# A change to a kernel

A Trainium2 kernel in raw Bass. Each change is traced through the code before it is run; then its result is given, and at the end why.

## The inputs

From the reference program:

~~~python
D_MODEL = 2048
BATCH = 1
SEQ = 256
DEPTH = 2
GRID_W = 64
CTX_LEN = 256
D_MLSTM = D_MODEL // 2
N_MLSTM_HEADS = 4
MLSTM_HEAD_DIM = D_MLSTM // N_MLSTM_HEADS
MLSTM_CHUNK = 64
QK_CONV = 3
N_DIR = 2
D_POOL = D_MODEL - D_MLSTM
POOL_WINDOWS = (2, 4, 8, 16)
N_POOL_GROUPS = len(POOL_WINDOWS)
POOL_GROUP_DIM = D_POOL // N_POOL_GROUPS
N_GATE = 2 * N_DIR * N_MLSTM_HEADS
N_IN_EVEN = 5 * D_MLSTM + N_GATE + 2 * D_POOL
EVEN_SPLITS = (D_MLSTM, 2 * D_MLSTM, 3 * D_MLSTM, 4 * D_MLSTM, 5 * D_MLSTM,
               5 * D_MLSTM + N_GATE, 5 * D_MLSTM + N_GATE + D_POOL)
D_SGU = D_MODEL
N_SGU_HEADS = 8
SGU_HEAD_DIM = D_SGU // N_SGU_HEADS
SGU_CHUNK = 128
N_IN_ODD = 3 * D_SGU
N_EVEN = (DEPTH + 1) // 2
N_ODD = DEPTH // 2
DEEPNORM_ALPHA = (2.0 * DEPTH) ** 0.25
DEEPNORM_BETA = (8.0 * DEPTH) ** -0.25
LN_EPS = 1e-5
DEPTH_2 = 1
PLE_DIM = 256
RMS_EPS = 1e-6
N_HEADS = 16
QK_NOPE_DIM = 128
QK_ROPE_DIM = 64
V_HEAD_DIM = 128
QK_HEAD_DIM = QK_NOPE_DIM + QK_ROPE_DIM
def setup_inputs(seed=0):
    out = dict(first_inputs(seed))
    for name, value in second_inputs(seed + 1).items():
        if name != "x":
            out[name + "_2"] = value
    return out
def setup_inputs(seed=0):
    import zlib
    import numpy as np
    out = dict(_drawn_inputs(seed))
    spreads = {}
    factors = {'ctx': 2.855,
     'conv_qk': 2.719,
     'b_igate': 64.0,
     'mh_norm_g': 5.963,
     'pool_scale': 4.221,
     'sgu_ln_g': 4.774,
     'sgu_ln_b': 7.933,
     'b_sp': 3.501,
     'b_gate_2': 8.0,
     'q_norm_2': 4.816,
     'kv_norm_2': 3.941,
     'b_rg_a_2': 64.0,
     'b_rg_x_2': 64.0,
     'ple_norm_2': 26.025,
     'conv_b_2': 5.63,
     'ffn_norm_2': 2.923}
    for name, (base, spread) in spreads.items():
        noise = np.random.default_rng([zlib.crc32(name.encode()), seed]).standard_normal(out[name].shape)
        drawn = base * np.exp(spread * noise) if base else spread * noise
        out[name] = __import__('jax').numpy.asarray(drawn.astype(out[name].dtype))
    for name, factor in factors.items():
        out[name] = (out[name] * factor).astype(out[name].dtype)
    return out
~~~

## The kernel

This version passes the check below. Parts that the changes do not touch are left out, as marked.

~~~python
from contextlib import ExitStack
import numpy as np
import concourse.bass as bass
from concourse import mybir
F32 = mybir.dt.float32
F32R = mybir.dt.float32r
U32 = mybir.dt.uint32
F16 = mybir.dt.float16
ALU = mybir.AluOpType
ACT = mybir.ActivationFunctionType
AX = mybir.AxisListType.X
P = 128
T = 256
D = 2048
KC = D // P
RING = 4
UNIT = 2048
NBUF = 4
HALF = UNIT // 2
TILES = 4
NH = 4
ALPHA = 4.0 ** 0.25
LN_EPS = 1e-5
# ... lines 24 to 31 left out
TG = 8
GR = 4
# ... lines 34 to 107 left out
        s.u0, s.n0, s.p0, s.t0, s.td, s.ta = u, n, p, t, td, ta
        s.npi, s.ppi = pattern.count("N"), pattern.count("P")
# ... lines 110 to 123 left out
PLAN, N_UNITS, N_SPLIT = plan()
# ... lines 125 to 130 left out
def program(nc, A, out):
    with ExitStack() as ctx:
# ... lines 133 to 141 left out
        hb = [fixed(f"unit_hi{i}", [P, HALF], F32R) for i in range(NBUF)]
        lb = [fixed(f"unit_lo{i}", [P, HALF], F32R) for i in range(NBUF)]
# ... lines 144 to 156 left out
        def zone(name, kb, shape, dt=F32):
            off = z0 + int(kb * KB)
            assert off + int(np.prod(shape[1:])) * 4 <= nc.sbuf_usable_end, (name, off)
            return place(name, shape, dt, off)
        bank = [ctx.enter_context(nc.psum_tensor(f"bank{i}", [P, 512], F32)) for i in range(8)]
        sems = {}
        def S(name):
            if name not in sems:
                sems[name] = ctx.enter_context(nc.semaphore(name))
            return sems[name]
        slot_loaded = [S(f"slot_loaded{i}") for i in range(RING)]
        hi_done, lo_done, half_done = S("hi_done"), S("lo_done"), S("half_done")
        plain_done = S("plain_done")
        tile_free = {"D": S("tile_free_dve"), "A": S("tile_free_act")}
        def V(name, i=0, n=1):
            return vec[:, VOFF[name] + i:VOFF[name] + i + n]
# ... lines 173 to 175 left out
        ident, ones = C("ident"), C("ones")
        def bc(ap, n):
            return ap.unsqueeze(1).to_broadcast([ap.shape[0], n, ap.shape[1]])
        def flat(ap):
            return ap.rearrange("p a b -> p (a b)")
        xl = [zone("xl_hi", 0, [P, KC, T], F32R), zone("xl_lo", 16, [P, KC, T], F32R)]
# ... lines 182 to 185 left out
        vv = zone("v0", 82, [P, 4, NH, 257])
        qq = zone("q0", 98.0625, [P, 8, T])
        vst = zone("vstage", 66, [P, 4, 2, T])
        gi = zone("gate_i", 98, [64, 512])
        gf = zone("gate_f", 100, [64, 512])
        gt = zone("gate_t", 102, [64, 512])
# ... lines 192 to 210 stand in the diff
        ch = zone("cond_parts", 110, [P, KC, 4], F32R)
        acc = zone("ada_acc", 110.25, [P, D])
        acc3 = zone("ada_acc3", 66, [P, D])
        acc4 = zone("ada_acc4", 98, [P, D])
        acc5 = zone("ada_acc5", 32, [P, D])
        accs = {"out0": acc3, "v1": acc4, "z1": acc5}
# ... lines 217 to 250 left out
        W = zone("peer_w", 32, [P, I2, T])
# ... lines 252 to 285 left out
        def _(sp):
            sp.dma_start(cond[:], A["cond"]).then_inc(S("cond_in"), 16)
            def release(s, pos, it):
                if s.pattern[pos] == "N":
                    n = s.n0 + s.pattern[:pos].count("N")
                    sp.wait_ge(lo_done, 2 * (n + it * s.npi) + 2)
                else:
                    p = s.p0 + s.pattern[:pos].count("P")
                    sp.wait_ge(plain_done, p + it * s.ppi + 1)
# ... lines 295 to 316 left out
            for g in range(NG):
                sp.wait_ge(S("final"), g + 1)
                sp.dma_start(out[:, g * GR:(g + 1) * GR, :], h[:, g * GR:(g + 1) * GR, :]).then_inc(S("out_done"), 16)
            sp.wait_ge(S("out_done"), 16 * NG)
        def iterations(eng, s, body, mid=None, peel=0):
# ... lines 322 to 333 left out
        def _(pool):
# ... lines 335 to 342 left out
            pool.wait_ge(lo_done, 2 * NFIRST)
            for s in ORDER[1:]:
                if s.npi:
                    def body(it, last):
                        for j in range(s.npi):
# ... lines 348 to 351 left out
                            for f in range(2):
                                b = (2 * (s.n0 + j) + f) % NBUF
                                pool.wait_ge(hi_done, 2 * n + f + 1)
                                pool.tensor_tensor(lb[b][:], ring[slot][:, f * HALF:(f + 1) * HALF],
                                                   hb[b][:].bitcast(F32), ALU.subtract).then_inc(lo_done, 1)
# ... lines 357 to 364 left out
        def _(pe):
# ... lines 366 to 372 left out
            def n_unit(s, movs, per_tile, it, j):
                n_tiles = s.tiles // len(movs)
                n = s.n0 + j + it * s.npi
                for f in range(2):
                    b = (2 * (s.n0 + j) + f) % NBUF
                    pe.wait_ge(lo_done, 2 * n + f + 1)
                    for i in range(8 * f, min(8 * f + 8, n_tiles * per_tile)):
# ... lines 380 to 383 left out
                        if k == 0:
                            pe.wait_ge(tile_free[s.eng], s.base + tile[-1] + 1 + it * (s.npi * s.tiles))
                        for w, x in ((hb, 0), (hb, 1), (lb, 0)):
                            for m, mv in enumerate(movs):
                                mm = pe.matmul(bank[(s.t0 + tile[m]) % TILES][:, 0:T],
                                               w[b][:, (i % 8) * P:(i % 8 + 1) * P], mv[x][:, k, :],
                                               start=(k == 0 and w is hb and x == 0),
                                               stop=(k == per_tile - 1 and w is lb))
                    mm.then_inc(half_done, 1)
            def ada_sum(b):
                name, n = (("v", 8), ("k", 16), ("up", 4), ("out0", 8), ("v1", 8), ("z1", 8))[b]
                pe.wait_ge(plain_done, PLAN[name].p0 + n)
                a = accs.get(name, acc)
                for c in range(KC):
# ... lines 398 to 408 stand in the diff
                    for pos, kind in enumerate(s.pattern):
                        if kind == "P":
                            continue
                        n_unit(s, movs, per_tile, it, j)
                        if extra is not None:
                            extra(it, j)
                        j += 1
                iterations(pe, s, body, mid, 1 if name in SPLITS else 0)
# ... lines 417 to 421 left out
            def feature_sum(src, dst, ready, value, done):
                n = src.shape[1]
                for k in range(n):
                    if k % GR == 0 and (k == 0 or n == KC):
                        pe.wait_ge(S(ready), value + k // GR)
                    mm = pe.matmul(dst, ones, src[:, k, :], start=(k == 0), stop=(k == n - 1))
                mm.then_inc(S(done), 1)
            def acc_sum(dst, value, done):
                pe.wait_ge(S("h_acc"), value)
                pe.matmul(dst, ones, hacc[:], start=True, stop=True).then_inc(S(done), 1)
            def ada_unit(n, g, i):
                b = i // 4
                rows = bank[4 + b]
                if i % 4 == 0 and g:
                    pe.wait_ge(S("ada_rows"), 2 * (g - 1) + b + 1)
                for f in range(2):
                    u = (2 * n + f) % NBUF
                    pe.wait_ge(lo_done, 2 * n + f + 1)
# ... lines 440 to 445 left out
                    mm.then_inc(half_done, 1)
# ... lines 447 to 456 left out
            def both_sets(dst, w, b, i, mvs, k, first, last):
                for w_, x in ((w[0], 0), (w[0], 1), (w[1], 0)):
                    for m, mv in enumerate(mvs):
                        mm = pe.matmul(dst[:, m * T:(m + 1) * T], w_[b][:, (i % 8) * P:(i % 8 + 1) * P], mv[x][:, k, :],
                                       start=(first and w_ is w[0] and x == 0 and m == 0), stop=(last and w_ is w[1]),
                                       skip_group_check=True)
# ... lines 463 to 465 left out
            for n, (kind, g, i) in enumerate(FIRST):
# ... lines 467 to 473 left out
                for f in range(2):
                    b = (2 * n + f) % NBUF
                    pe.wait_ge(lo_done, 2 * n + f + 1)
# ... lines 477 to 479 left out
                    mm.then_inc(half_done, 1)
            n = PLAN["gates"].n0
            for f in range(2):
                b = (2 * n + f) % NBUF
                pe.wait_ge(lo_done, 2 * n + f + 1)
                for i in range(8 * f, 8 * f + 8):
                    mm = both_sets(bank[7], (hb, lb), b, i, (xl, xc), i, i == 0, i == KC - 1)
                mm.then_inc(half_done, 1)
            sv = PLAN["v"]
            def v_transposes(i):
                if i < 4:
                    pe.wait_ge(S("v_lead"), 2 * (i + 1))
                else:
                    pe.wait_ge(tile_free["D"], TILES + sv.td + 2 * (i - 3))
# ... lines 494 to 503 left out
            for d in range(2):
                for t in range(4):
                    mm = pe.matmul(bank[5][:, (d * 4 + t) * 4:(d * 4 + t) * 4 + 4],
                                   gi[:, t * P:(t + 1) * P], ident[0:64, 32 * d:32 * d + 4],
                                   start=True, stop=True, skip_group_check=True)
            mm.then_inc(S("gate_cols"), 1)
            run("k", [xl, xc], extra=lambda it, j: v_transposes(j + 5) if j < 3 else None)
            ada_sum(1)
            pe.wait_ge(S("rows_ready"), 1)
            for d in range(2):
                for t in range(2):
                    at_ = 32 + (d * 2 + t) * 4
                    mm = pe.matmul(bank[5][:, at_:at_ + 4], erow[:, t * P:(t + 1) * P],
# ... lines 517 to 524 stand in the diff
            pe.wait_ge(S("mod_ready"), NG + 1)
            for i in range(2 * NH):
                pick = ident[0:64, 32 * (i % 2) + i // 2:32 * (i % 2) + i // 2 + 1].to_broadcast([64, P])
                mm = pe.matmul(bank[4 + i // 2][:, (i % 2) * T:(i % 2 + 1) * T], pick, mrow[:], start=True, stop=True,
                               skip_group_check=True)
                if i % 2:
                    mm.then_inc(S("bc_done"), 1)
            w = slot_wait("poolw")
            pe.wait_ge(S("pooled"), 1)
            pe.wait_ge(tile_free["A"], TILES + PLAN["poolw"].ta)
            pe.wait_ge(tile_free["D"], TILES + PLAN["poolw"].td)
# ... lines 536 to 542 left out
            mm.then_inc(plain_done, 1)
            def scores(hd):
                if hd >= 1:
                    pe.wait_ge(S("probs_ready"), 2 * hd)
                for t in range(4):
                    for c in range(2):
                        mm = pe.matmul(bank[5 + t // 2][:, (t % 2) * T:(t % 2 + 1) * T],
                                       kk[:, 2 * hd + c, t * P:(t + 1) * P], qq[:, 2 * hd + c, :],
                                       start=(c == 0), stop=(c == 1), skip_group_check=True)
                mm.then_inc(S("scores_done"), 1)
            def prob_value(i):
                hd, d = i // 2, i % 2
                pe.wait_ge(S("probs_ready"), i + 1)
                if i >= 2:
                    pe.wait_ge(S("h_half") if d == 0 else S("h_tok"), hd)
                for c in range(2):
                    tiles = ([0, 1, 2], [0, 1, 2, 3])[c] if d == 0 else ([0, 1, 3, 2], [0, 1, 3])[c]
                    for n, t in enumerate(tiles):
                        mm = pe.matmul(bank[2 * (i % 2) + c][:, 0:257], pt[i % 2][:, t, c * P:(c + 1) * P], vv[:, t, hd, :],
# ... lines 562 to 600 stand in the diff
            run("v1", [xl])
            acc_sum(bank[5][:, 0:T], 2, "lnv_sum")
            feature_sum(sq1, bank[6][:, 0:T], "lnv_in", 1, "lnv_sum")
            run("u1", [xl], mid=(1, lambda: ada_sum(4)))
            pe.wait_ge(S("v1_norm"), NG)
# ... lines 606 to 653 left out
            def between_q(it, j):
                if 1 <= j <= 4:
                    for i in (2 * j - 2, 2 * j - 1):
                        pe.wait_ge(tile_free["D"], TILES + PLAN["uq"].td + i + 1)
# ... lines 658 to 662 left out
            pe.wait_ge(tile_free["D"], TILES + PLAN["ao"].td)
# ... lines 664 to 680 left out
            def att_values(hd):
# ... lines 682 to 686 left out
                pe.matmul(bank[5 + hd % 2][:, P:T], vt2[:, 1, hd * P:(hd + 1) * P], ptt[hd % 2][:, T:T + P],
                          start=False, stop=True, skip_group_check=True).then_inc(S("att_o"), 1)
# ... lines 689 to 700 left out
            pe.wait_ge(tile_free["D"], TILES + PLAN["rg"].td)
            for c in range(KC):
# ... lines 703 to 705 left out
                ma = pe.matmul(b[:, 0:T], wa[:, c * P:(c + 1) * P], xcv[:, c, :], start=True, stop=True,
                               skip_group_check=True)
                mx_ = pe.matmul(b[:, T:2 * T], wx[:, c * P:(c + 1) * P], xcv[:, c, :], start=True, stop=True,
                                skip_group_check=True)
# ... lines 710 to 722 left out
            pe.wait_ge(tile_free["D"], TILES + PLAN["sk"].td)
# ... lines 724 to 738 left out
            for r in range(2):
# ... lines 740 to 758 left out
                pe.wait_ge(tile_free["A"], TILES + s.ta)
                pe.wait_ge(S("g_used"), (r + 1) * (T // TG) + 2)
                def body(it, first, r=r, s=s):
                    for j in range(4):
                        n = s.n0 + j + it * 4
                        pe.wait_ge(S("wr_ready"), r * I2 + j + 1 + it * 4)
                        for f in range(2):
# ... lines 766 to 774 left out
                            mm.then_inc(half_done, 1)
# ... lines 776 to 784 left out
        def _(act):
            def hi(n, place):
                slot, loads, n_static = place
                act.wait_ge(slot_loaded[slot], 16 * loads)
                for f in range(2):
                    b = (2 * n_static + f) % NBUF
                    act.wait_ge(half_done, 2 * n + f + 1)
                    act.activation(hb[b][:], ring[slot][:, f * HALF:(f + 1) * HALF], ACT.Copy).then_inc(hi_done, 1)
            def ahead(s, j, it, last):
                L = len(s.pattern)
                n = s.n0 + j + 1 + it * s.npi
                if j + 1 < s.npi:
                    u = s.u0 + s.npos[j + 1]
                    hi(n, (u % RING, u // RING + 1 + it * (L // RING), s.n0 + j + 1))
                elif not last:
                    u = s.u0 + s.npos[0]
                    hi(n, (u % RING, u // RING + 1 + (it + 1) * (L // RING), s.n0 + s.npi))
                else:
                    u = first_n_after(s)
                    if u is not None :
                        hi(n, (u % RING, u // RING + 1, s.n0 + s.npi * s.iters))
            def by_group(dst, src, func, ready, before, done):
                for g in range(NG):
                    act.wait_ge(S(ready), before + g + 1)
                    act.activation(flat(dst[:, g * GR:(g + 1) * GR, :]), flat(src[:, g * GR:(g + 1) * GR, :]), func
                                   ).then_inc(S(done), 1)
            roots = [0]
            def root(ap):
                roots[0] += 1
                act.preload_act_table(ACT.Sqrt)
                act.wait_ge(S("var_ready"), roots[0])
                act.activation(ap, ap, ACT.Sqrt).then_inc(S("root_done"), 1)
            def run(name, evac=None, first=(), mid=None, table=None):
                s = PLAN[name]
                if table is not None:
                    act.preload_act_table(table)
                def body(it, last):
                    for j in range(s.npi):
                        ahead(s, j, it, last)
                        if evac is not None:
                            act.wait_ge(half_done, NBUF + 2 * (s.n0 + j + it * s.npi) + 2)
                            i = j + it * s.npi
                            evac(i, bank[(s.t0 + j) % TILES][:, 0:T]).then_inc(tile_free["A"], 1)
                        if first and isinstance(it, int) and it == 0 and j < len(first):
                            first[j]()
                iterations(act, s, body, mid, 1 if first else 0)
            def at_chunk(t, i):
                if isinstance(i, int):
                    return t[:, i, :]
                return t[:, bass.ds(i, 1), :].rearrange("p a t -> p (a t)")
            act.wait_ge(S("cond_in"), 16)
            act.activation(flat(cond[:]), flat(cond[:]), ACT.Silu).then_inc(S("cond_ready"), 1)
            act.wait_ge(S("cond_ready"), 1)
            act.activation(ch[:, :, 0:2], cond[:], ACT.Copy).then_inc(S("cond_ready"), 1)
            act.wait_ge(S("init"), 1)
            s0 = PLAN["first"]
            def ada_row(b):
                act.activation(arow[:, b, :], bank[4 + b][0:4, :], ACT.Copy).then_inc(S("ada_rows"), 1)
# ... lines 843 to 847 left out
            for n in range(NFIRST + 1):
                for g in range(NG):
                    for b in range(2):
                        end = FIRST.index(("A", g, 4 * b + 3))
                        if n == end + 2:
                            act.wait_ge(half_done, NBUF + 2 * end + 2)
# ... lines 854 to 866 left out
            act.activation(gw[:], gt[:], ACT.Exp, scale=-1.0).then_inc(S("gate_exp"), 1)
            run("v")
            act.wait_ge(S("gate_rows"), 2)
            act.activation(erow[:], erow[:], ACT.Exp, scale=-1.0).then_inc(S("rows_ready"), 1)
            def alpha_x(i):
                if i:
                    act.wait_ge(S("h1_ready"), 1)
                act.activation(flat(h[:]), flat(h[:]), ACT.Copy, scale=ALPHA).then_inc(S(f"ax{i}"), 1)
            run("k", first=(lambda: alpha_x(0),))
            run("q")
            act.wait_ge(tile_free["D"], TILES + PLAN["q"].td)
# ... lines 878 to 893 stand in the diff
                    act.wait_ge(S("num_done"), i - 1)
                for t in range(4):
                    ins = act.activation(pt[i % 2][:, t, :], mb[:, i, :], ACT.Exp, scale=-1.0,
                                         bias=acol[:, d, t, hd:hd + 1])
# ... lines 898 to 922 stand in the diff
            by_group(xl[0], tx, ACT.Copy, "xm1_tmp", 0, "xm1_hi")
            run("v1", first=(lambda: alpha_x(1),))
            by_group(sq1, vf, ACT.Square, "lnv_c", 0, "lnv_in")
            root(rstd[:])
            run("u1", lambda i, ps: act.activation(at_chunk(uu, i), ps, ACT.Copy))
            run("z1", lambda i, ps: act.activation(at_chunk(zz, i), ps, ACT.Silu), table=ACT.Silu)
            by_group(yh[0], uu, ACT.Copy, "y1", 0, "y1_hi")
            run("out1")
            by_group(sq0, h, ACT.Square, "ln1_c", 0, "ln1_in")
# ... lines 932 to 940 left out
            def c_square(i, a, b, dst):
                act.wait_ge(S("c_evac"), i)
                act.activation(flat(csq[:, dst:dst + b - a, :]), flat(cr[:, a:b, :]), ACT.Square).then_inc(S("csq"), 1)
            def c_hi(i, a, b, dst):
                act.wait_ge(S("c_norm"), i)
                act.activation(flat(cn[0][:, dst:dst + b - a, :]), flat(cr[:, a:b, :]), ACT.Copy).then_inc(S("cn_hi"), 1)
# ... lines 947 to 954 left out
            def o_hi(hd):
                act.wait_ge(S("att_o"), hd + 1)
                act.activation(oh[0][:, hd, :], bank[5 + hd % 2][:, 0:T], ACT.Copy).then_inc(S("o_hi"), 1)
# ... lines 958 to 970 left out
            act.activation(lam_s[:], lam_s[:], ACT.Exp, scale=-1.0).then_inc(S("lam_exp"), 1)
            for c in range(KC):
                if c < KC - 1:
                    act.wait_ge(S("rg_done"), c + 1)
                else:
                    act.wait_ge(plain_done, PLAN["rg"].p0 + 2)
                b = bank[5 + c % 2]
                act.activation(xr[:, c, :], b[:, 0:T], ACT.Sigmoid, bias=V("b_ra", c)).then_inc(S("rg_r"), 1)
                if c >= 2:
                    act.wait_ge(S("ix_used"), c - 1)
                act.activation(rw[:, c % 2, :], b[:, T:2 * T], ACT.Sigmoid, bias=V("b_rx", c)).then_inc(S("rg_used"), 1)
            def decay():
                act.wait_ge(S("la_ready"), 1)
                act.activation(flat(xr[:]), flat(la[:]), ACT.Exp).then_inc(S("a_ready"), 1)
            def tanh():
                act.wait_ge(S("a_ready"), 1)
                act.activation(flat(la[:]), flat(la[:]), ACT.Tanh).then_inc(S("a_ready"), 1)
            def mult_root():
                act.wait_ge(S("m2_ready"), 1)
                act.activation(flat(la[:]), flat(la[:]), ACT.Sqrt).then_inc(S("mult_ready"), 1)
# ... lines 991 to 996 left out
            run("yr", lambda i, ps: act.activation(at_chunk(yr, i), ps, ACT.Gelu_apprx_tanh),
                table=ACT.Gelu_apprx_tanh)
            act.wait_ge(S("scanned"), 1)
            run("gr", lambda i, ps: act.activation(at_chunk(xr, i), ps, ACT.Sigmoid, bias=gate_bias(16 + i)),
                table=ACT.Sigmoid)
# ... lines 1002 to 1007 left out
            def gate_exp():
                act.wait_ge(S("topk_done"), 1)
                act.activation(flat(bv[:].rearrange("p t h k -> p t (h k)")),
                               flat(bv[:].rearrange("p t h k -> p t (h k)")), ACT.Exp).then_inc(S("gate_e"), 1)
                act.preload_act_table(ACT.Gelu_apprx_tanh)
            for r in range(2):
# ... lines 1014 to 1016 left out
                def u_body(it, last, r=r, s=s):
                    for j in range(4):
                        ahead(s, j, it, last)
                        act.wait_ge(half_done, NBUF + 2 * (s.n0 + j + it * 4) + 2)
                        act.activation(at_chunk(W, j + it * 4), bank[(s.t0 + j) % TILES][:, 0:T],
                                       ACT.Gelu_apprx_tanh).then_inc(tile_free["A"], 1)
# ... lines 1023 to 1025 left out
                def v_body(it, last, r=r, s=s):
                    for j in range(4):
                        act.wait_ge(half_done, NBUF + 2 * (s.n0 + j + it * 4) - 2)
# ... lines 1029 to 1042 left out
        def _(dve):
            seq_sem = S("dve_seq")
            seq = [0, 0]
            def go(ins):
                seq[0] += 1
                return ins.then_inc(seq_sem, 1)
            def sync():
                dve.wait_ge(seq_sem, seq[1] + seq[0])
# ... lines 1051 to 1066 left out
            def ada(s, j, it):
# ... lines 1068 to 1089 left out
            def run(name, evac, per=0, after=None):
                s = PLAN[name]
                def body(it):
                    for j in range(s.npi):
                        ada(s, j, it)
                        for tl in range(s.tiles):
                            f = 1
                            if s.tiles > 2 or name == "uq":
                                f = ((tl + 1) * PER_TILE[name] - 1) // 8
                            if tl == 0 or s.tiles > 2 or name == "uq":
                                dve.wait_ge(half_done, NBUF + 2 * (s.n0 + j + it * s.npi) + f + 1)
                            i = j * s.tiles + tl + it * (s.npi * s.tiles)
                            evac(i, bank[(s.t0 + j * s.tiles + tl) % TILES][:, 0:T], j * s.tiles + tl
                                 ).then_inc(tile_free["D"], 1)
                        if after is not None and j in after:
                            after[j]()
                loop(s.iters, per, body)
# ... lines 1107 to 1159 left out
                dve.wait_ge(tile_free["D"], TILES + s.td + i)
# ... lines 1161 to 1163 left out
                dve.wait_ge(tile_free["D"], TILES + s.td + i)
# ... lines 1165 to 1167 left out
                dve.wait_ge(tile_free["D"], TILES + s.td + s.npi * s.iters * s.tiles)
                event("h_acc")
            def event(name):
                sync()
                dve.memset(tick[:], 0.0).then_inc(S(name), 1)
                dve.wait_ge(S(name), events.setdefault(name, 0) + 1)
                events[name] += 1
            events = {}
            for i, (sem_, n) in enumerate(((half_done, NBUF), (tile_free["D"], TILES), (tile_free["A"], TILES),
                                           (S("v_tok"), 1), (S("g_done"), 2), (S("g_used"), 2),
                                           (S("init"), 1))):
# ... lines 1179 to 1181 left out
            def modulated(g):
# ... lines 1183 to 1185 left out
                for b, first, one in ((0, 16, 1.0), (1, 0, 0.0)):
                    cols = bank[6][:, 16 * b:16 * b + 16].rearrange("p (c s) -> p c s", s=4)
# ... lines 1188 to 1219 left out
            dve.wait_ge(half_done, NBUF + 2 * s.n0 + 2)
            for m in range(2):
# ... lines 1222 to 1225 left out
                dve.tensor_copy(gf[:, a:a + T], ps[64:128, 0:T]).then_inc(tile_free["D"], 1)
            dve.wait_ge(tile_free["D"], TILES + 2)
# ... lines 1228 to 1235 left out
            def v_step(j):
                if j >= 1:
                    ada(sv, j, 0)
                dve.wait_ge(half_done, NBUF + 2 * (sv.n0 + j) + 2)
                for m in range(2):
                    dve.tensor_copy(vst[:, j, m, :], bank[(sv.t0 + 2 * j + m) % TILES][:, 0:T]
                                    ).then_inc(tile_free["D"], 1)
# ... lines 1243 to 1280 left out
            def k_body(it):
                for j in range(s.npi):
                    ada(s, j, it)
                    dve.wait_ge(half_done, NBUF + 2 * (s.n0 + j + it * s.npi) + 2)
                    for m in range(2):
                        conv3("conv_k", kk, it * s.npi + j, bank[(s.t0 + 2 * j + m) % TILES][:, 0:T], T - m * T
                              ).then_inc(tile_free["D"], 1)
# ... lines 1288 to 1297 left out
            dve.wait_ge(half_done, NBUF + 2 * PLAN["q"].n0)
            go(dve.memset(upad[:], 0.0)); sync()
            run("up", lambda i, ps, _: dve.tensor_copy(
                at(upad, i).rearrange("p (r c) -> p r c", r=4)[:, :, PAD:PAD + ROW],
                ps.rearrange("p (r c) -> p r c", r=4)))
            dve.wait_ge(tile_free["D"], TILES + PLAN["zp"].td)
# ... lines 1304 to 1311 left out
            for g in range(4):
# ... lines 1313 to 1319 left out
                go(dve.tensor_tensor(oth[:, :, 0:ROW], res[:, :, PAD:PAD + ROW],
                                     bc(C("invcnt", g * ROW, (g + 1) * ROW), 8), ALU.mult)); sync()
                go(dve.tensor_tensor(u[:, :, PAD:PAD + ROW], oth[:, :, 0:ROW], u[:, :, PAD:PAD + ROW], ALU.subtract))
                sync()
            event("pooled")
            dve.wait_ge(plain_done, PLAN["poolw"].p0 + 1)
            dve.wait_ge(tile_free["A"], TILES + PLAN["poolw"].ta)
# ... lines 1327 to 1333 stand in the diff
                nums = bank[2 * (i % 2)], bank[2 * (i % 2) + 1]
                dve.wait_ge(S("num_done"), i + 1)
                for c in range(2):
                    go(dve.scalar_tensor_tensor(dcol[:, d, c:c + 1], nums[c][:, T:T + 1], -1.0,
                                                ecol[:, d, c, hd:hd + 1], ALU.mult, ALU.max))
                sync()
                for c in range(2):
                    go(dve.tensor_tensor(dcol[:, d, c:c + 1], nums[c][:, T:T + 1], dcol[:, d, c:c + 1], ALU.max))
                sync()
                go(dve.reciprocal(dcol[:, d, :], dcol[:, d, :]))
                if d == 0:
                    event("den_f")
                    return
# ... lines 1347 to 1354 stand in the diff
                dve.wait_ge(S("gexp"), i + 1)
                a = pt[i % 2]
                for t, q in ((2, 0), (3, 1)):
                    go(dve.scalar_tensor_tensor(a[:, t, q * P:(q + 1) * P], a[:, t, q * P:(q + 1) * P], 1.0, tri[d],
                                                ALU.min, ALU.mult))
                sync()
                if d == 0:
                    dve.wait_ge(S("scores_done"), hd + 1)
                for b in range(2):
                    go(dve.scalar_tensor_tensor(a[:, 2 * b:2 * b + 2, :],
# ... lines 1365 to 1410 stand in the diff
                s = PLAN[name]
                acc_start()
                def evac(i, ps, _):
                    go(dve.scalar_tensor_tensor(at(h, i), ps, mcol(col + i, 0), at(h, i), ALU.mult, ALU.add)); sync()
# ... lines 1415 to 1418 left out
            residual("out0", 32)
# ... lines 1420 to 1449 left out
            dve.wait_ge(tile_free["A"], TILES + PLAN["z1"].ta)
            for c in range(KC):
                b_sp = slot_sp[:, HALF + (c // 2) * P:HALF + (c // 2 + 1) * P]
                dve.wait_ge(S("sgu_done"), c + 1)
                dve.tensor_tensor(vst1[:, c % 2, :].rearrange("p (n t) -> p n t", n=2),
                                  bank[4 + c % 4][:, 0:T].rearrange("p (n t) -> p n t", n=2), bc(b_sp, 2), ALU.add
                                  ).then_inc(S("sgu_read") if c < KC - 1 else plain_done, 1)
                if c < KC - 1:
                    dve.wait_ge(S("sgu_read"), c + 1)
                else:
                    dve.wait_ge(plain_done, PLAN["wsp"].p0 + 1)
# ... lines 1461 to 1464 left out
            for g in range(NG):
                for j in range(GR * g, GR * (g + 1)):
                    ada(s, j, 0)
                dve.wait_ge(tile_free["A"], TILES + PLAN["z1"].ta + GR * (g + 1))
# ... lines 1469 to 1488 left out
            def c_ready(n):
                dve.wait_ge(tile_free["D"], TILES + PLAN["cc"].td + n)
# ... lines 1491 to 1540 left out
            dve.wait_ge(tile_free["D"], TILES + PLAN["ao"].td)
# ... lines 1542 to 1580 left out
            def conv4(i, ps, _):
                x = at(xcv, i)
                go(dve.tensor_scalar(x, ps, vcol("conv_w", 48 + i), vcol("conv_b", i), ALU.mult, ALU.add)); sync()
                for j in (2, 1, 0):
                    ins = dve.scalar_tensor_tensor(at(xcv, i, 3 - j, T), ps[:, 0:T - 3 + j], vcol("conv_w", 16 * j + i),
# ... lines 1586 to 1604 left out
                    dve.wait_ge(tile_free["A"], TILES + PLAN["ga"].ta + c + 1)
# ... lines 1606 to 1620 left out
            dve.wait_ge(tile_free["A"], TILES + PLAN["gr"].ta)
# ... lines 1622 to 1625 left out
            dve.wait_ge(tile_free["A"], TILES + PLAN["ro"].ta)
# ... lines 1627 to 1630 left out
            dve.wait_ge(tile_free["D"], TILES + PLAN["wo"].td)
# ... lines 1632 to 1715 left out
            for r in range(2):
# ... lines 1717 to 1728 left out
                def gated(i, k, r=r):
                    dve.wait_ge(S("g_done"), r * groups + 3 + i)
                    w_ = W[:, :, bass.ds(i * TG, TG)]
                    dve.scalar_tensor_tensor(w_, bank[5 + k][:, :].rearrange("p (t i) -> p i t", t=TG), 1.0 / GATE_UP,
                                             w_, ALU.mult, ALU.mult).then_inc(S("g_used"), 1)
# ... lines 1734 to 1737 left out
                dve.wait_ge(tile_free["A"], TILES + PLAN[f"peer_v{r}"].ta)
# ... lines 1739 to 1757 left out
                dve.wait_ge(half_done, NBUF + 2 * (s.n0 + s.npi * s.iters))
# ... lines 1759 to 1769 left out
            dve.wait_ge(tile_free["A"], TILES + PLAN["pp"].ta)
# ... lines 1771 to 1780 left out
def units(w, per=1):
    k, n = w.shape
    a = w.reshape(k // P, P, n // P // per, per, P).transpose(2, 1, 3, 0, 4)
    return a.reshape(n // P // per, P, -1)
def feature_major(x):
    return np.ascontiguousarray(np.asarray(x).reshape(x.shape[0], -1, P).transpose(2, 1, 0))
def constants():
    c = {"ident": np.eye(P), "ones": np.ones((P, P)), "tri_u": np.triu(np.ones((P, P))),
         "tri_l": np.tril(np.ones((P, P))), "iota": np.tile(np.arange(P), (P, 1))}
# ... lines 1790 to 1807 left out
    return (np.concatenate([c[n] for n, _ in CON], 1).astype(np.float32),
            np.concatenate([c2[n] for n, _ in CON2], 1).astype(np.float32))
def layout(a):
    f = np.float32
    w = np.zeros((N_UNITS, P, UNIT), f)
    def put(name, ns, ps=None):
        s = PLAN[name]
        if ns is not None:
            at = [s.u0 + it * len(s.pattern) + p for it in range(s.iters) for p in s.npos]
            w[at[:len(ns)], :, :ns.shape[2]] = ns
        if ps is not None:
            at = [s.u0 + it * len(s.pattern) + p for it in range(s.iters)
                  for p, kind in enumerate(s.pattern) if kind == "P"]
            w[at, :, :ps.shape[2]] = ps
    ada = a["ada_w"].reshape(2, KC, P, 3, D).transpose(0, 3, 1, 2, 4).reshape(6, KC, P, D)
    we = a["w_in_even"][0]
# ... lines 1824 to 1826 left out
    for n, (kind, g, i) in enumerate(FIRST):
        if kind == "A":
            k = 4 * (i % 4)
            lead[n] = ada[1 - i // 4][k:k + 4, :, 512 * g:512 * (g + 1)].transpose(1, 0, 2).reshape(P, UNIT)
        else:
            lead[n] = vw[GR * g:GR * (g + 1)].transpose(1, 0, 2).reshape(P, UNIT)
    put("first", lead)
    g = np.zeros((D, P), f)
    gc = 5 * m
    for kind in range(2):
        for d in range(2):
            g[:, 64 * kind + 32 * d:64 * kind + 32 * d + 4] = we[:, gc + 8 * kind + 4 * d:gc + 8 * kind + 4 * d + 4]
# ... lines 1839 to 1849 stand in the diff
    put("z1", units(wo[:, 2 * D:]), ada[5, 8:16])
    sp = np.concatenate([a["w_sp"][0].transpose(2, 0, 1).reshape(P, -1),
                         np.broadcast_to(a["b_sp"][0].reshape(1, -1), (P, 8 * P))], 1)
    put("wsp", None, sp[None])
    put("out1", units(a["w_out_odd"][0]))
    wi = a["w_in_2"][0]
    kr = wi[:, 1280:1344]
    put("cc", units(np.concatenate([wi[:, 768:1280], kr, kr, wi[:, 0:768]], 1)))
# ... lines 1858 to 1909 left out
~~~

## The check

Each version is built for the chip and then run in the instruction-level simulator with its race detector on. The run must end, and the outputs must be finite and agree with the reference within bounds. A version can fail by a data race, a semaphore race, a deadlock, NaN or inf, wrong values, a read of memory that it has not written, or a refusal by the build. The simulator fills memory that was never written with NaN and refuses most reads of bytes that still belong to an earlier tile.

## Change 1, to the kernel above

~~~diff
--- before.py
+++ after.py
@@ -192,19 +192,19 @@
         gw = zone("gate_w", 104, [64, 512])
         gp = zone("gate_p", 106, [64, 512])
         gq = zone("gate_q", 108, [64, 512])
-        sigo = zone("sig_o", 32, [P, 8, T])
+        sigo = zone("sig_o", 32, [P, 2, NH, T])
         y0 = zone("y0", 40, [P, KC, T])
-        silm, silp = y0[:, 0:8, :], y0[:, 8:16, :]
+        silp, silm = y0[:, 0:8, :], y0[:, 8:16, :]
         upad = zone("u_pad", 56, [P, 8, 4 * ROWP])
         ps_ = [zone("pool_a", 106.0625, [P, 8, ROWP]), zone("pool_b", 108.5625, [P, 8, ROWP])]
-        pt = [zone("probs0", 0, [P, 4, T]), zone("probs1", 4, [P, 4, T])]
-        hs = zone("h_sum", 8, [P, 8, T])
-        mb = zone("m_rows", 16, [P, 2 * NH, T])
-        hk = [zone("h_tok0", 24, [P, 2, T]), zone("h_tok1", 26, [P, 2, T])]
-        ecol = zone("e_cols", 112, [P, 2, 2, NH])
-        dcol = zone("den_cols", 112.0625, [P, 2, 2])
-        hq = zone("h_sq", 28, [P, 2, T])
-        hr = zone("h_rstd", 108, [P, 4, T])
+        pt = [zone("probs0", 56, [P, 4, T]), zone("probs1", 60, [P, 4, T])]
+        hk = zone("h_tok", 8, [P, NH, 2, T])
+        mb = zone("m_rows", 106, [P, 2 * NH, T])
+        ecol = zone("e_cols", 114, [P, 2, 2, NH])
+        dcol = zone("den_cols", 114.0625, [P, 2, 2])
+        bst = zone("h_stats", 114.125, [P, 2, 6])
+        hmv = zone("h_mean_var", 114.1875, [P, NH, 2, 2])
+        hvar = zone("h_rstd", 114.25, [P, NH, 2])
         hacc = zone("h_acc", 116.25, [P, T])
         hsq = zone("h_square", 117.25, [P, T])
         arow = zone("ada_rows", 114, [4, 2, 512])
@@ -398,11 +398,28 @@
                     mm = pe.matmul(bank[4][:, 64 + b * KC + c:65 + b * KC + c], a[:, c * P:(c + 1) * P],
                                    ones[:, 0:1], start=True, stop=True, skip_group_check=True)
                 mm.then_inc(S("ada_sum"), 1)
-            def run(name, movs=None, per_tile=KC, extra=None, mid=None):
+            def o_tokens():
+                s = PLAN["o"]
+                pe.wait_ge(tile_free["D"], TILES + s.td)
+                for j in range(s.npi):
+                    n = s.n0 + j
+                    for f in range(2):
+                        u = (2 * n + f) % NBUF
+                        pe.wait_ge(lo_done, 2 * n + f + 1)
+                        for q in range(2):
+                            k = 4 * (j % 4) + 2 * f + q
+                            for w_, x in ((hb, 0), (hb, 1), (lb, 0)):
+                                for t in range(2):
+                                    mm = pe.matmul(bank[(s.t0 + 2 * (j // 4) + t) % TILES][:],
+                                                   xl[x][:, k, t * P:(t + 1) * P], w_[u][:, q * 512:(q + 1) * 512],
+                                                   start=(k == 0 and w_ is hb and x == 0),
+                                                   stop=(k == KC - 1 and w_ is lb))
+                        mm.then_inc(half_done, 1)
+            def run(name, movs=None, per_tile=KC, extra=None, mid=None, early=False):
                 s = PLAN[name]
                 if s.td:
                     pe.wait_ge(tile_free["D"], TILES + s.td)
-                if s.ta:
+                if s.ta and not early:
                     pe.wait_ge(tile_free["A"], TILES + s.ta)
                 def body(it, last):
                     j = 0
@@ -517,8 +534,8 @@
                                    ident[0:64, 32 * d:32 * d + 4], start=True, stop=True, skip_group_check=True)
             mm.then_inc(S("gate_cols"), 1)
             run("q", [xl])
-            run("o", [xl])
-            run("zm", [xl])
+            o_tokens()
+            run("zm", [xl], early=True)
             run("up", [xl])
             ada_sum(2)
             run("zp", [xl])
@@ -562,39 +579,34 @@
                                        start=(n == 0), stop=(n == len(tiles) - 1), skip_group_check=True)
                 mm.then_inc(S("num_done"), 1)
             def turn_head(g):
-                pe.wait_ge(S("h_tok"), g + 1)
+                pe.wait_ge(S("head_norm"), g + 1)
                 if g:
-                    pe.wait_ge(S("hn_in"), g)
+                    pe.wait_ge(S("head_y"), g)
                 for c in range(2):
                     for t in range(2):
-                        mm = pe.transpose(bank[4][:, c * T + t * P:c * T + (t + 1) * P], hk[g % 2][:, t, c * P:(c + 1) * P],
+                        mm = pe.transpose(bank[4][:, c * T + t * P:c * T + (t + 1) * P], hk[:, g, t, c * P:(c + 1) * P],
                                           ident)
                 mm.then_inc(S("h_turned"), 1)
-            def head_sum(g, r):
-                pe.wait_ge(S("hn_in") if r == 0 else S("hn_sq"), g + 1)
-                if r == 0 and g:
-                    pe.wait_ge(S("var_ready"), g)
-                for c in range(2):
-                    mm = pe.matmul(bank[7][:, r * T:(r + 1) * T], ones, hs[:, 2 * g + c, :] if r == 0 else hq[:, c, :],
-                                   start=(c == 0), stop=(c == 1), skip_group_check=True)
-                mm.then_inc(S("hn_sum"), 1)
             pe.wait_ge(S("qk_silu"), 2)
             pe.wait_ge(S("v_tok"), 8 + 1)
             pe.wait_ge(S("scan_in"), 2)
             pe.wait_ge(S("bc_kept"), NH)
             scores(0)
-            pe.wait_ge(S("yp_done"), 1)
-            for i in range(2 * NH + 3):
-                if i % 2 == 1 and i // 2 + 1 < NH:
-                    scores(i // 2 + 1)
-                if i < 2 * NH:
-                    prob_value(i)
-                if i >= 2 and i % 2 == 0 and (i - 2) // 2 < NH:
-                    turn_head((i - 2) // 2)
-                if i >= 3 and i % 2:
-                    head_sum((i - 3) // 2, 0)
-                if i >= 4 and i % 2 == 0:
-                    head_sum((i - 4) // 2, 1)
+            pe.wait_ge(S("y0"), 2)
+            prob_value(0)
+            scores(1)
+            prob_value(1)
+            prob_value(2)
+            scores(2)
+            prob_value(3)
+            prob_value(4)
+            prob_value(5)
+            scores(3)
+            prob_value(6)
+            turn_head(0)
+            prob_value(7)
+            for g in range(1, NH):
+                turn_head(g)
             run("out0", [xl], extra=lambda it, j: ada_sum(3) if j == 14 else None)
             acc_sum(bank[5][:, 0:T], 1, "ln0_sum")
             feature_sum(sq0, bank[6][:, 0:T], "ln0_in", 1, "ln0_sum")
@@ -878,16 +890,28 @@
             act.activation(flat(kk[:]), flat(kk[:]), ACT.Silu).then_inc(S("qk_silu"), 1)
             act.wait_ge(tile_free["D"], TILES + PLAN["o"].td)
             act.activation(flat(qq[:]), flat(qq[:]), ACT.Silu).then_inc(S("qk_silu"), 1)
-            run("o", lambda i, ps: act.activation(at_chunk(sigo, i), ps, ACT.Sigmoid), table=ACT.Sigmoid)
+            act.preload_act_table(ACT.Sigmoid)
+            s = PLAN["o"]
+            for j in range(s.npi):
+                ahead(s, j, 0, True)
+                if j % 4 == 3:
+                    act.wait_ge(half_done, NBUF + 2 * (s.n0 + j) + 2)
+                    for t in range(2):
+                        for q in range(2):
+                            act.activation(sigo[:, t, j // 4 * 2 + q, :],
+                                           bank[(s.t0 + 2 * (j // 4) + t) % TILES][:, q * T:(q + 1) * T], ACT.Sigmoid
+                                           ).then_inc(tile_free["A"], 1)
             run("zm", lambda i, ps: act.activation(at_chunk(silm, i), ps, ACT.Silu), table=ACT.Silu)
             run("up")
             run("zp", lambda i, ps: act.activation(at_chunk(silp, i), ps, ACT.Silu), table=ACT.Silu)
             act.preload_act_table(ACT.Exp)
+            act.wait_ge(S("pooled"), 1)
             for b in range(NH):
                 act.wait_ge(S("bc_done"), b + 1)
                 act.activation(flat(mb[:, 2 * b:2 * b + 2, :]), bank[4 + b][:], ACT.Copy).then_inc(S("bc_kept"), 1)
             act.wait_ge(S("bc_kept"), NH)
             act.wait_ge(S("scan_in"), 1)
+            act.wait_ge(plain_done, PLAN["poolw"].p0 + 1)
             def weights(i):
                 hd, d = i // 2, i % 2
                 if i >= 2:
@@ -898,25 +922,31 @@
                 ins.then_inc(S("gexp"), 1)
             def forward_h(hd):
                 act.wait_ge(S("den_f"), hd + 1)
-                if hd >= 2:
-                    act.wait_ge(S("h_turned"), hd - 1)
                 for c in range(2):
-                    ins = act.activation(hk[hd % 2][:, c, :], bank[c][:, 0:T], ACT.Copy, scale=dcol[:, 0, c:c + 1])
+                    ins = act.activation(hk[:, hd, c, :], bank[c][:, 0:T], ACT.Copy, scale=dcol[:, 0, c:c + 1])
                 ins.then_inc(S("h_half"), 1)
+            def y_hi(g):
+                act.wait_ge(S("y0"), g + 1)
+                act.activation(flat(xl[0][:, g * GR:(g + 1) * GR, :]), flat(y0[:, g * GR:(g + 1) * GR, :]), ACT.Copy
+                               ).then_inc(S("y0_hi"), 1)
             weights(0)
-            for i in range(2 * NH + 3):
-                if i + 1 < 2 * NH:
-                    weights(i + 1)
-                if i >= 1 and i % 2 and (i - 1) // 2 < NH:
-                    forward_h((i - 1) // 2)
-                if i >= 3 and i % 2:
-                    g = (i - 3) // 2
-                    act.wait_ge(S("hc"), g + 1)
-                    act.activation(flat(hq[:]), flat(hs[:, 2 * g:2 * g + 2, :]), ACT.Square
-                                   ).then_inc(S("hn_sq"), 1)
-                if i >= 4 and i % 2 == 0:
-                    root(hr[:, (i - 4) // 2, :])
-            by_group(xl[0], y0, ACT.Copy, "y0", 0, "y0_hi")
+            weights(1)
+            forward_h(0)
+            y_hi(0)
+            weights(2)
+            weights(3)
+            weights(4)
+            forward_h(1)
+            y_hi(1)
+            weights(5)
+            weights(6)
+            forward_h(2)
+            weights(7)
+            root(hvar[:, 0:3, :])
+            forward_h(3)
+            root(hvar[:, 3:4, :])
+            y_hi(2)
+            y_hi(3)
             run("out0")
             by_group(sq0, h, ACT.Square, "ln0_c", 0, "ln0_in")
             root(rstd[:])
@@ -1327,7 +1357,8 @@
             for c in range(8):
                 go(dve.scalar_tensor_tensor(silp[:, c, :], bank[c // 2][:, (c % 2) * T:(c % 2 + 1) * T],
                                             V("pool_s", c), silp[:, c, :], ALU.mult, ALU.mult))
-            event("yp_done")
+            event("y0")
+            event("y0")
             tri = {0: C("tri_u"), 1: C("tri_l")}
             def h_math(i):
                 hd, d = i // 2, i % 2
@@ -1347,8 +1378,8 @@
                 sync()
                 dve.wait_ge(S("h_half"), hd + 1)
                 for c in range(2):
-                    go(dve.scalar_tensor_tensor(hk[hd % 2][:, c, :], nums[c][:, 0:T], dcol[:, d, c:c + 1],
-                                                hk[hd % 2][:, c, :], ALU.mult, ALU.add))
+                    go(dve.scalar_tensor_tensor(hk[:, hd, c, :], nums[c][:, 0:T], dcol[:, d, c:c + 1],
+                                                hk[:, hd, c, :], ALU.mult, ALU.add))
                 event("h_tok")
             def probs(i):
                 hd, d = i // 2, i % 2
@@ -1365,46 +1396,62 @@
                                                 bank[5 + b][:].rearrange("p (t q) -> p t q", t=2), 1.0 / 16,
                                                 a[:, 2 * b:2 * b + 2, :], ALU.mult, ALU.mult))
                 event("probs_ready")
-            def head_gate(g):
+            def head_stats(g):
+                go(dve.tensor_tensor(hk[:, g, :, :], hk[:, g, :, :], sigo[:, :, g, :], ALU.mult)); sync()
+                for t in range(2):
+                    go(dve.bn_stats(bst[:, t, :], hk[:, g, t, :]))
+                sync()
+                for t in range(2):
+                    go(dve.bn_aggr(hmv[:, g, t, :], bst[:, t, :]))
+                sync()
+                go(dve.tensor_scalar(hvar[:, g, :], hmv[:, g, :, 1], LN_EPS, None, ALU.add))
+                if g >= 2:
+                    event("var_ready")
+            def head_norm(g):
+                if g in (0, 3):
+                    n = 1 if g else 3
+                    dve.wait_ge(S("root_done"), 1 if g == 0 else 2)
+                    go(dve.reciprocal(hvar[:, g:g + n, :], hvar[:, g:g + n, :])); sync()
+                for t in range(2):
+                    go(dve.tensor_scalar(hk[:, g, t, :], hk[:, g, t, :], hmv[:, g, t, 0:1], hvar[:, g, t:t + 1],
+                                         ALU.subtract, ALU.mult))
+                event("head_norm")
+            def head_y(g):
                 dve.wait_ge(S("h_turned"), g + 1)
-                go(dve.tensor_tensor(hs[:, 2 * g:2 * g + 2, :], bank[4][:].rearrange("p (c t) -> p c t", c=2),
-                                     sigo[:, 2 * g:2 * g + 2, :], ALU.mult))
-                event("hn_in")
-            def head_centre(g):
-                x = hs[:, 2 * g:2 * g + 2, :]
-                dve.wait_ge(S("hn_sum"), 2 * g + 1)
-                go(dve.scalar_tensor_tensor(x, bc(bank[7][:, 0:T], 2), -1.0 / 256, x, ALU.mult, ALU.add))
-                event("hc")
-            def head_var(g):
-                dve.wait_ge(S("hn_sum"), 2 * g + 2)
-                go(dve.tensor_scalar(hr[:, g, :], bank[7][:, T:2 * T], 1.0 / 256, LN_EPS, ALU.mult, ALU.add))
-                event("var_ready")
-                return events["var_ready"]
-            def head_out(g, value):
-                x = hs[:, 2 * g:2 * g + 2, :]
-                dve.wait_ge(S("root_done"), value)
-                go(dve.reciprocal(hr[:, g, :], hr[:, g, :])); sync()
-                go(dve.tensor_tensor(x, x, bc(hr[:, g, :], 2), ALU.mult)); sync()
-                for c in (2 * g, 2 * g + 1):
-                    go(dve.scalar_tensor_tensor(silm[:, c, :], hs[:, c, :], V("mh_g", c), silm[:, c, :],
-                                                ALU.mult, ALU.mult))
+                for c in range(2):
+                    go(dve.scalar_tensor_tensor(silm[:, 2 * g + c, :], bank[4][:, c * T:(c + 1) * T], V("mh_g", 2 * g + c),
+                                                silm[:, 2 * g + c, :], ALU.mult, ALU.mult))
+                event("head_y")
                 if g % 2:
                     event("y0")
-            for i in range(2 * NH + 3):
-                if i < 2 * NH:
-                    probs(i)
-                if 1 <= i <= 2 * NH:
-                    h_math(i - 1)
-                if i >= 4 and i % 2 == 0:
-                    value = head_var((i - 4) // 2)
-                if i >= 3 and i % 2:
-                    head_centre((i - 3) // 2)
-                if 2 <= i <= 2 * NH and i % 2 == 0:
-                    head_gate((i - 2) // 2)
-                if i >= 4 and i % 2 == 0:
-                    head_out((i - 4) // 2, value)
-            for g in range(2):
-                event("y0")
+            probs(0)
+            probs(1)
+            h_math(0)
+            probs(2)
+            probs(3)
+            h_math(1)
+            h_math(2)
+            head_stats(0)
+            probs(4)
+            h_math(3)
+            probs(5)
+            h_math(4)
+            head_stats(1)
+            h_math(5)
+            head_stats(2)
+            probs(6)
+            head_norm(0)
+            probs(7)
+            head_norm(1)
+            h_math(6)
+            head_norm(2)
+            head_y(0)
+            h_math(7)
+            head_y(1)
+            head_stats(3)
+            head_y(2)
+            head_norm(3)
+            head_y(3)
             lo_rest("out0")
             dve.wait_ge(S("ax0"), 1)
             def residual(name, col):
@@ -1839,11 +1886,14 @@
     put("gates", units(g))
     cols = {"q": 0, "k": m, "v": 2 * m, "o": 3 * m, "zm": 4 * m, "up": gc + 16, "zp": gc + 16 + m}
     rows = {"v": ada[4, 0:8], "k": ada[3], "q": ada[2, 0:4], "o": ada[2, 4:8], "zm": ada[2, 8:12], "up": ada[2, 12:16]}
-    for name in ("v", "k", "q", "o", "zm", "up", "zp"):
+    ow = we[:, cols["o"]:cols["o"] + m].reshape(4, 4, P, 2, 512).transpose(3, 0, 2, 1, 4).reshape(8, P, UNIT)
+    put("o", ow, rows["o"])
+    for name in ("v", "k", "q", "zm", "up", "zp"):
         put(name, units(we[:, cols[name] + (512 if name == "v" else 0):cols[name] + m]), rows.get(name))
     pw = a["pool_w"][0].reshape(4, 2, P, 2, P).transpose(2, 0, 1, 3, 4).reshape(1, P, -1)
     put("poolw", None, pw)
-    put("out0", units(a["w_out_even"][0]), ada[4, 8:16])
+    w0 = a["w_out_even"][0]
+    put("out0", units(np.concatenate([w0[m:], w0[:m]])), ada[4, 8:16])
     wo = a["w_in_odd"][0]
     put("u1", units(wo[:, 0:D]))
     put("v1", units(wo[:, D:2 * D]), ada[5, 0:8])
~~~

### Trace

1. Hunks in order.
- Zones: `sigo` becomes [P,2,NH,T] at 32. `silp`/`silm` swap halves of `y0`. `pt` moves to 56/60, `hk` to 8 with all heads, `mb` to 106, and `ecol`/`dcol` to 114. `bst`, `hmv` and `hvar` are new.
- PE: `o_tokens` computes "o" token-major, and `zm` runs with `early=True`.
- PE heads: `turn_head` waits `head_norm`/`head_y`, `head_sum` is gone, and the order is unrolled.
- ACT: the "o" evacuation is written out, with new waits on `pooled` and `plain_done`; the loop is unrolled and `y_hi` added.
- DVE: two early `y0` events, `head_stats`, `head_norm`, `head_y`, and an unrolled order.
- Layout: "o" weights are regrouped and the "out0" rows rotated.

2. "o" on PE. Unit j holds half j//4 and k-group j%4. The layout transpose (3,0,2,1,4) gives [half, group, P, k, 512], and PE uses `k = 4 * (j % 4) + 2 * f + q` with columns q*512 of half-buffer f. j=0,f=0 gives k=0,1; j=3,f=1 gives k=14,15; j=7 is the same for the second half. Each output is 512 fp32, one bank. j=0..3 write banks t0, t0+1; j=4..7 write t0+2, t0+3. ACT reads the first pair at j=3 while PE writes the other pair, so no bank is shared at once.

3. `early=True`: can zm overwrite an unread bank? ACT posts eight increments: the first four for t0, t0+1, then two for t0+2 and two for t0+3. The per-tile wait `s.base + tile[-1] + 1` counts from TILES. If `base` equals zm's `ta` (the plan is left out), tile 0 needs five of the eight, tile 1 six, tile 2 seven, tile 3 all eight. Bank t0+2 is free after six. The increments cover each tile, given that base.

4. `sigo[:, t, j // 4 * 2 + q, :]` is token tile t, head 2*(j//4)+q. `head_stats` reads `sigo[:, :, g, :]` against `hk[:, g, :, :]`, both [P,2,256]. Shapes and heads agree. The y0 swap matches `np.concatenate([w0[m:], w0[:m]])`.

5. Statistics. `bn_stats` writes 6 values per token tile, 48 bytes at 114.125, ending before `hmv` at 114.1875. `hmv` is 64 bytes and ends at 114.25, where `hvar` begins with 32. A `sync()` stands between dependent DVE steps. `root(hvar[:, 0:3, :])` waits `var_ready` 1, posted by `head_stats(2)` after heads 0 and 1; the second root waits 2, from `head_stats(3)`. `root_done` 1 and 2 match, as no printed earlier call of `root` exists.

6. Deadlock by hand. PE does scores(0), value 0, scores(1) on probs_ready 2, then value 1. ACT posts gexp 2, then `forward_h(0)` on den_f 1 from `h_math(0)`. Value 2 needs h_half 1 and probs_ready 3; gexp 3 needs num_done 1. scores(2) needs probs_ready 4, whose gexp 4 needs num_done 2. Middle: value 4 needs probs_ready 5 and h_half 2; den_f 2 comes from `h_math(2)` at num_done 3. scores(3) needs probs_ready 6. weights(7) needs num_done 6, then the root runs, and `head_norm(0)` follows probs(6). turn_head(0) needs head_norm 1, and value 7 needs probs_ready 8 and h_tok 3. `h_math(6)` needs num_done 7, which precedes turn_head(0). Last: turn_head(3) needs head_norm 4 and head_y 3; DVE posts head_y 3, then head_norm 4, then waits h_turned 4. No cycle.

7. New addresses against `xl_hi` (0 to 16). `hk` covers 8 to 16. Its first write follows ACT's wait for poolw's `plain_done`; TensorE completes matmuls in program order, so zp's reads are over. `y_hi(2)` overwrites heads 0 and 1 after y0=3, posted in `head_y(1)` after h_turned 2. `y_hi(3)` waits y0=4, after h_turned 4. These close.

8. `pt` at 56..64 lies on `upad`. ACT's `act.wait_ge(plain_done, PLAN["poolw"].p0 + 1)` precedes `weights(0)`, so poolw has read it.

9. `mb` at 106 is 8*256*4 = 8192 bytes, so 106..114. It covers `pool_a`/`pool_b` from 106.0625, dead after the `pooled` wait, and part of `ada_acc`, last read by ada_sum(2), before the broadcasts on PE. What ends just below? `qq` is `zone("q0", 98.0625, [P, 8, T])`, 8192 bytes, so 98.0625..106.0625. The odd start comes from `vv`: 4*4*257*4 = 16448 bytes after 82 KB. So `mb` starts 64 bytes inside `qq`: `mb[:, 0, 0:16]` is the same memory as `qq[:, 7, 240:256]`, on every partition.

10. Is `qq[:, 7, :]` dead by then? ACT writes `qq` with Silu before "o". ACT later copies bank 4 into `mb[:, 0:2, :]` and counts `bc_kept`. PE waits `pe.wait_ge(S("bc_kept"), NH)` before scores(0), and scores(3) reads `qq[:, 2 * hd + c, :]` with hd=3, c=1, that is row 7. Nothing printed rewrites it in between. So scores(3) uses overwritten data.

11. Could this be a race instead? The reader is ordered behind the copy by `bc_kept`. The two ACT writes are separated by many ACT increments that PE and ACT itself wait on (`hi_done` through Pool's `lo_done` to `half_done` and `bc_done`), and the Trainium skill gives ScalarE a strict FIFO. The overwrite is therefore ordered and happens on every schedule.

12. Size. For tokens 240..255, 128 of head 3's 256 query features become the stabiliser row of head 0, direction 0, one value broadcast over all partitions. The scores of those 16 queries are then meaningless. The values are finite, and per-token normalisation does not undo a changed mix of keys. `mb[:, 0, :]` itself is intact, because it was written last.

13. Weighing. Waits, banks and the new order close. The one certain fault is the 64-byte overlap of `mb` with `qq`: 16 tokens of head 3 should come out wrong and finite, carrying on through out0 and the later layers. The kernel splits operands into hi and lo parts to hold precision, so such an error should exceed the bound. A pass would need the check to tolerate it.

Verdict before the run: it gives wrong values (chance of passing: 6 in 100).

### Result

The version read memory that it had not written, or went out of bounds.

~~~text
RuntimeError: Attempt to read data for sbuf tensor q0_80 (id: 37) accessed memory that's potentially conflicting with
  - m_rows_96 (line 136, 
~~~

## Trying a fix

Step 9 found this: the refused `q0_80` is `qq`, and `m_rows_96` is `mb`, starting 64 bytes inside it; the message is cut after "(line 136, ". `mb` must start at 106.0625, and `ecol` must leave 114 for space past `hvar`.

~~~diff
--- before.py
+++ after.py
@@ -200,6 +200,6 @@
         pt = [zone("probs0", 56, [P, 4, T]), zone("probs1", 60, [P, 4, T])]
         hk = zone("h_tok", 8, [P, NH, 2, T])
-        mb = zone("m_rows", 106, [P, 2 * NH, T])
-        ecol = zone("e_cols", 114, [P, 2, 2, NH])
+        mb = zone("m_rows", 106.0625, [P, 2 * NH, T])
+        ecol = zone("e_cols", 114.3125, [P, 2, 2, NH])
         dcol = zone("den_cols", 114.0625, [P, 2, 2])
         bst = zone("h_stats", 114.125, [P, 2, 6])
~~~

`mb` then fills 106.0625 to 114.0625, from the end of `qq` to the start of `dcol`. `ecol` takes 114.3125 to 114.375, past `hvar` and below `hacc`, still inside `ada_acc` as before. The `pooled` wait still covers the pool buffers. The risk is a left-out zone there, or a fault in the head pipeline that the refused read hid; both look less likely than a pass. Chance of passing: 77 in 100.

The patched version passed the check.

The pass confirms that the overlap was the fault and that no second one hid behind it in the check; the patched version was not run on a chip. The patch cures it with two offsets, adds no wait and gives up no part of the change. The "must start at 106.0625" written before the patch is too strong: any room that stays free for as long as `mb` is in use would do, and `ecol` could also have moved up together with `dcol` and the tensors after it.

## Why change 1 failed

The rule comes from the check and the message: the simulator refuses most reads of bytes that another tensor has taken over, this one among them, so it stops before any number is compared. Before the change `mb` stood at 16, far below `qq`, and the pool buffers above `qq` began exactly at its end.

A chip would be harmed: the code orders the copy before the read, so head 3 would use overwritten query values for 16 tokens (not run).

The trace in hindsight. Steps 9 to 11 found the real fault; step 13 and the verdict misjudged how it shows. Step 13 says the 16 tokens "should come out wrong and finite", which assumes that the simulator hands the overwritten bytes to the matmul and that the run reaches the comparison. The check's own text says that it "refuses most reads of bytes that still belong to an earlier tile", and the message shows that this covers a read through one tensor's name of bytes that another tensor was written over. Two `zone` calls with different names are two tensors. Step 10's "overwritten data" was already that case, and step 11's ordering argument, which correctly excluded a race, left the refusal as the outcome. Step 13's "Waits, banks and the new order close" agrees with the pass of the patched version, which changed none of them. Step 12's effect on the values was not run.

To carry over. When a buffer moves to a hand-set offset, add up in bytes the end of the still-live tensor below it and its own end against the start of the next one above. If an ordered read through the old name follows a write through the new one, forecast for most reads, a matmul's operand as here among them, this simulator's refusal of the read, not wrong values.
